# A change to a kernel

A Trainium2 kernel in raw Bass. Each change is traced through the code before it is run; then its result is given, and at the end why.

## The inputs

From the reference program:

~~~python
D_MODEL = 2048
BATCH = 1
SEQ = 256
DEPTH = 1
POOL_WIDTH = D_MODEL // 2
POOL_WINDOWS = (2, 4, 8, 16)
POOL_GROUPS = len(POOL_WINDOWS)
POOL_GROUP_DIM = POOL_WIDTH // POOL_GROUPS
SB_HEAD_DIM = 128
SB_HEADS = (D_MODEL // 2) // SB_HEAD_DIM
SB_WIDTH = SB_HEADS * SB_HEAD_DIM
N_BRANCHES = 2
IN_WIDTH = POOL_WIDTH + 3 * SB_WIDTH + N_BRANCHES * D_MODEL
D_FF = 4 * D_MODEL
Q_BLOCK = 128
N_MOD = 6
EPS = 1e-6
ATTN_WIDTH = D_MODEL // 2
ATTN_HEAD_DIM = 128
ATTN_HEADS = ATTN_WIDTH // ATTN_HEAD_DIM
DILATED_BRANCHES = ((128, 1), (512, 4), (2048, 16))
ROPE_THETA = 500000.0
ROPE_DIM = ATTN_HEAD_DIM // 4
HG_WIDTH = D_MODEL - ATTN_WIDTH
HG_EXPAND = 128
HG_HEADS = HG_WIDTH // HG_EXPAND
HG_CHUNK = 64
MIX_WIDTH = ATTN_WIDTH + HG_WIDTH
IN_COLS = 3 * ATTN_WIDTH + 4 * HG_WIDTH
D_FF_2 = 4 * D_MODEL
_drawn_inputs = setup_inputs
def setup_inputs(seed=0):
    out = dict(first_inputs(seed))
    for name, value in second_inputs(seed + 1).items():
        if name != "x":
            out[name + "_2"] = value
    return out
def setup_inputs(seed=0):
    import zlib
    import numpy as np
    out = dict(_drawn_inputs(seed))
    spreads = {}
    factors = {'norm1_w': 5.295,
     'q_norm_w': 8.0,
     'k_norm_w': 8.0,
     'pool_scale': 3.775,
     'norm1_w_2': 4.807,
     'q_norm_w_2': 8.0,
     'k_norm_w_2': 8.0,
     'attn_out_norm_w_2': 36.458,
     'hg_lb_logits_2': 8.0,
     'hg_norm_w_2': 8.0,
     'norm2_w_2': 11.031,
     'norm2_w': 3.852}
    for name, (base, spread) in spreads.items():
        noise = np.random.default_rng([zlib.crc32(name.encode()), seed]).standard_normal(out[name].shape)
        drawn = base * np.exp(spread * noise) if base else spread * noise
        out[name] = __import__('jax').numpy.asarray(drawn.astype(out[name].dtype))
    for name, factor in factors.items():
        out[name] = (out[name] * factor).astype(out[name].dtype)
    return out
~~~

## The kernel

This version passes the check below. Parts that the changes do not touch are left out, as marked.

~~~python
import math
from contextlib import ExitStack
import numpy as np
import concourse.bass as bass
from concourse import mybir
F32 = mybir.dt.float32
F32R = mybir.dt.float32r
I32 = mybir.dt.int32
ALU = mybir.AluOpType
ACT = mybir.ActivationFunctionType
AX = mybir.AxisListType.X
D = 2048
S = 256
# ... lines 14 to 16 left out
LEVELS = 7
HD = 128
INV_SQRT = float(1.0 / np.sqrt(128.0))
IN2_ORDER = [6, 8, 10, 7, 9, 11, 0, 2, 1, 3, 4, 5, 12, 13]
AUP, BUP, WO, FF, IN2, OA, OB, FG, NW = 128, 144, 160, 192, 448, 560, 576, 592, 848
POOL0 = 71
# ... lines 23 to 29 stand in the diff
GM0 = 544
PIECES = ([(n, 0, 2) for n in range(12)]
          + [(n, 0, 4) for n in range(12, 16)] + [(0, 2, 4), (1, 2, 4)]
          + [(0, 4, 6), (1, 4, 6)] + [(n, 2, 6) for n in range(2, 6)]
# ... lines 34 to 41 left out
def summed(q, part):
    return (0, 2, 3, 4)[q] + part + 1
# ... lines 44 to 47 left out
def second(ap, l):
    return ap.rearrange("p (n two h) -> p n two h", two=2, h=1 << l)[:, :, 1, :]
def packed(ap, l):
    return ap.rearrange("p (n h) -> p n h", h=1 << l)
def constants():
    i = np.arange(128)
    s, t = i[:, None], i[None, :]
    sq = {
        "ident": (s == t),
        "lt": (s < t),
        "neglt": np.where(s < t, 0.0, -BIG),
        "nge": -(s >= t).astype(np.float32),
        "nones": -np.ones((128, 128)),
        "ones": np.ones((128, 128)),
    }
    c_sq = np.concatenate([np.asarray(sq[k], np.float32) for k in CONST_SQ], 1)
    c_st = np.concatenate([np.asarray(sq[k], np.float32) for k in CONST_ST], 1)
    p = np.arange(S)
    pools = []
    for w in (2, 4, 8, 16):
        src, dst = p[:, None], p[None, :]
# ... lines 69 to 85 stand in the diff
    c = ((d >= 0) & (d <= 128)).astype(np.float32)
    for dil in (4, 16):
        c += (d >= 0) & (d % dil == 0)
    c_c = np.concatenate([c[0:128, 0:128], c[128:, :]], 1).astype(np.float32)
    c_n = np.where(c_c > 0, 0.0, -BIG).astype(np.float32)
    freq = np.float32(500000.0) ** (-(np.arange(16, dtype=np.float32) * np.float32(2.0)) / np.float32(32.0))
    c_f = np.broadcast_to(freq.astype(np.float32)[None, :], (128, 16))
    out = {"sq": c_sq, "st": c_st, "pool": c_pool, "tm": c_t, "lm": c_l, "cc": c_c, "cn": c_n, "freq": c_f}
    return {k: np.ascontiguousarray(v, dtype=np.float32) for k, v in out.items()}
def two_pi_parts(scale):
    left = [math.pi * 2 * scale]
    parts = []
    rest = 2 * math.pi
    for bits in (9, 9, 9):
# ... lines 100 to 102 left out
        parts.append(v * scale)
        rest -= v
    parts.append(float(np.float32(rest)) * scale)
    return parts
def f32(ap):
    return ap.bitcast(F32)
# ... lines 109 to 114 left out
def due(p, start, n, every, stages):
    for s in sorted(stages, reverse=True):
        i, rest = divmod(p - start - s, every)
        if rest == 0 and 0 <= i < n:
            yield i, s
# ... lines 120 to 171 left out
        self.slot, self.land, self.before = [0] * n, [0] * n, [None] * n
# ... lines 173 to 252 left out
        self.by_end, self.bank, self.ev, self.prev, self.at = {}, [], [], [], {}
# ... lines 254 to 301 left out
def program(nc, I, C, out):
# ... lines 303 to 305 left out
    with ExitStack() as ctx:
        def sb(name, shape, dt=F32, stack=ctx):
            return stack.enter_context(nc.sbuf_tensor(name, shape, dt))
        def sem(name):
            return ctx.enter_context(nc.semaphore(name))
        PS = ctx.enter_context(nc.psum_tensor("PS", [128, 8, 512], F32))
# ... lines 312 to 317 left out
        ACC = sb("ACC", [128, D])
# ... lines 319 to 330 left out
        phase = ExitStack()
# ... lines 332 to 335 left out
        phase = ExitStack()
# ... lines 337 to 343 left out
        phase = ExitStack()
# ... lines 345 to 360 left out
        phase = ExitStack()
# ... lines 362 to 364 left out
        phase = ExitStack()
        WX = sb("WX", [128, 2, 1024], F32R, phase)
        HG = sb("HG", [128, 3, 2, 1024], F32, phase)
        QK = sb("QK", [128, 3, 2, 1024], F32, phase)
        EX = sb("EX", [128, 1152], F32, phase)
        QP = sb("QP", [128, 1024], F32, phase)
# ... lines 371 to 384 stand in the diff
        CCN = sb("CCN", [128, 768], F32, phase)
        CNR = sb("CNR", [128, 384], F32R, phase)
        IR2 = sb("IR2", [128, 128], F32R, phase)
        phase.close()
        phase = ExitStack()
# ... lines 390 to 406 left out
        planes = {0: HG[:, 0], 2: HG[:, 1], 3: HG[:, 2], 1: HK[:, 0], 4: HK[:, 1]}
        K7 = KP[:, 896:1024]
# ... lines 409 to 451 left out
        s_raw = [sem(f"raw{i}_landed") for i in range(6)]
        s_c, s_sq, s_vec, s_x, s_pw = sem("c_landed"), sem("sq_landed"), sem("vec_landed"), sem("x_landed"), sem("pw_landed")
        s_gb, s_b2, s_cc, s_out = sem("gbias_landed"), sem("b2_landed"), sem("cc_landed"), sem("out_stored")
        s_cl, s_lg, s_pos = sem("cl_landed"), sem("logits_landed"), sem("pos_landed")
        s_hi, s_lo, s_ada, s_wdone = sem("w_hi"), sem("w_lo"), sem("ada_acc"), sem("w_used")
        s_ev = {"act": sem("bank_read_act"), "dve": sem("bank_read_dve")}
        s_sum, s_mod, s_g, s_diag = sem("ada_summed"), sem("mod_made"), sem("gate_made"), sem("ada_columns")
# ... lines 459 to 465 stand in the diff
        s_qsq, s_msr, s_rs, s_qkn = sem("qk_squares"), sem("qk_sums"), sem("rsqrt_step"), sem("qk_normed")
        s_stT, s_stq, s_stZ, s_stx, s_ste, s_stE, s_st3, s_stO = [sem("stick_" + x) for x in (
            "turned", "qk", "z", "softplus", "masked", "e", "a", "o")]
        s_str, s_sth, s_stl = sem("stick_constants"), sem("stick_hi"), sem("stick_lo")
        s_mg, s_mT, s_mh, s_ml = sem("merged"), sem("m_turned"), sem("m_hi"), sem("m_lo")
        s_x1, s_ssq = sem("x_added"), sem("x_squares")
        s_nd, s_nsq, s_ndg, s_nR, s_nT, s_nv, s_nh, s_nl = [sem("norm_" + x) for x in (
            "cols", "sqrt", "diagonals", "rows", "turned", "scaled", "hi", "lo")]
        s_half = sem("first_half_done")
        s_qr = sem("quarter_reduced")
# ... lines 476 to 485 stand in the diff
        s_osq, s_osr, s_on, s_hs, s_hT, s_hh, s_hl = [sem("mix_" + x) for x in (
            "squares", "sums", "normed", "gated", "turned", "hi", "lo")]
        s_asq, s_att, s_aT, s_ath, s_atl = [sem("attn_" + x) for x in ("squares", "scaled", "turned", "hi", "lo")]
        s_ccr = sem("cc_rounded")
        s_oag, s_rpn2 = sem("oa_gated"), sem("rope_products")
        order = [(0, 2), (0, 3), (0, 4), (0, 5), (1, 0), (1, 1), (1, 3), (1, 4), (1, 2), (1, 5)]
        fin, gates, cols, diags, reduced = {}, {}, {}, {}, {}
        mods = 3 * summed(3, 0)
        for b, g in order:
# ... lines 495 to 497 left out
            for n in range(4):
                tick = OA + 12 + n if by_pe else st.half_last[b, g, n // 2][0] + 3 + 2 * (n % 2)
                fin.setdefault(tick, []).append((b, g, n))
# ... lines 501 to 514 left out
        def _(e):
            e.dma_start(CS[:, 32:48], I["c"][0].rearrange("(p t) -> p t", t=16)).then_inc(s_c, 16)
            e.dma_start(CS[:, 48:64], I["c_2"][0].rearrange("(p t) -> p t", t=16)).then_inc(s_c, 16)
            for i, (kind, info, src) in enumerate(st.items):
# ... lines 519 to 532 left out
                e.dma_start(dst, src).then_inc(s_raw[st.slot[i]], 16)
# ... lines 534 to 540 left out
        def _(e):
            def mm(o, l, r, start, stop):
                return e.matmul(o, l, r, start=start, stop=stop, skip_group_check=True)
            def turn(o, i):
                return e.transpose(o, i, ident)
# ... lines 546 to 684 left out
            def stick(h, s):
                qk, e3 = QKT[:, h % 2, :], E3[:, h % 2, :]
                T, Z, O = PS[:, 4, :], PS[:, 5 + h % 2, :], PS[:, 7, :]
                kt, qt = qk[:, 256:512], qk[:, 0:256]
# ... lines 689 to 698 left out
                elif s == 2:
# ... lines 700 to 703 left out
                    mm(Z[:, 256:384], kt[:, 128:256], qt[:, 128:256], False, True).then_inc(s_stZ, 1)
                elif s == 5:
# ... lines 706 to 716 left out
                    mm(Z[:, 128:256], nones_r, low[:, 256:384], False, True).then_inc(s_stE, 1)
# ... lines 718 to 770 left out
                scaled_turn(at, 0)
                keep_on(unused, 2)
                scaled_turn(at, 1)
# ... lines 774 to 820 stand in the diff
                        e.wait_ge(s_hc, h + 1)
                    m = mm(o, A2[:, 0:128], HG[:, 1, t, hs], True, t == 0)
                    if t == 1:
                        m = mm(o, A2[:, 128:256], HG[:, 1, 0, hs], False, True)
                    m.then_inc(s_ho, 1)
            def dilated(h, s):
                b = h % 2
                hs = slice(h * 128, (h + 1) * 128)
                qk, p, pt = QT2[:, b, :], P2[:, b, :], PT2[:, b, :]
                T, Z, W, O = PS[:, 4, :], PS[:, 5, :], PS[:, 6, :], PS[:, 7, 0:256]
# ... lines 831 to 837 stand in the diff
                        for t in range(2):
                            m = turn(T[:, a * 256 + t * 128:a * 256 + t * 128 + 128], QK[:, a, t, hs])
                    m.then_inc(s_dT, 1)
                elif s == 2:
                    e.wait_ge(s_dq, h + 1)
                    if h > 0:
# ... lines 844 to 856 stand in the diff
                        e.wait_ge(s_hl, 2 if DIL0 + 2 * h + 6 < GM0 + 14 else 4)
                    turn(W[:, 0:128], p[:, 0:128])
                    turn(W[:, 128:256], p[:, 128:256])
                    turn(W[:, 256:384], p[:, 256:384]).then_inc(s_dW, 1)
                elif s == 8:
                    e.wait_ge(s_dc, h + 1)
                    if h == 0:
                        e.wait_ge(s_oo, 16)
# ... lines 865 to 868 left out
                    mm(O[:, 0:128], pt[:, 0:128], QK[:, 2, 0, hs], True, True)
                    mm(O[:, 128:256], pt[:, 128:256], QK[:, 2, 0, hs], False, False)
                    mm(O[:, 128:256], pt[:, 256:384], QK[:, 2, 1, hs], False, True).then_inc(s_dO, 1)
            def turn_hg(k):
# ... lines 873 to 883 left out
                for t in range(2):
                    m = turn(PS[:, 4 + 2 * (k % 2), t * 128:(t + 1) * 128], HG[:, 0, t, k * 128:(k + 1) * 128])
                m.then_inc(s_hT, 1)
            def turn_attn(k):
# ... lines 888 to 894 left out
                for t in range(2):
                    m = turn(PS[:, 4 + k % 4, t * 128:(t + 1) * 128], QK[:, 0, t, k * 128:(k + 1) * 128])
                m.then_inc(s_aT, 1)
            def side(p):
                if POOL0 <= p < POOL0 + 8:
                    (pool_map if (p - POOL0) % 2 else pool_mix)((p - POOL0) // 2)
                for h, s in due(p, STK0, 8, 2, (0, 2, 5, 7)):
                    stick(h, s)
                n, r = divmod(p - MIX0, 4)
                if 0 <= n < 4 and r < 2:
                    turn_mixed(4 * n + 2 * r)
                    turn_mixed(4 * n + 2 * r + 1)
# ... lines 907 to 913 stand in the diff
                if p in TURN_HG:
                    k = TURN_HG[p]
                    turn_hg(k)
# ... lines 917 to 923 left out
            for j in range(AUP):
# ... lines 925 to 931 left out
                for kk in range(2):
                    k = 2 * c + kk
                    e.wait_ge(s_al, k + 1)
# ... lines 935 to 993 left out
        def _(e):
            def af(o, i, f, **kw):
                return e.activation(o, i, f, **kw)
# ... lines 997 to 1040 left out
            def evac(q, t):
# ... lines 1042 to 1069 left out
                elif name == "in2":
                    n = IN2_ORDER[n]
                    which, half = n // 2, n % 2
# ... lines 1073 to 1125 left out
            def norm_begin(at):
# ... lines 1127 to 1140 left out
                af(rs[:, 1, :], PS[:, 7, 256:512], ACT.Copy).then_inc(s_nrc, 1)
# ... lines 1142 to 1149 left out
            def pool_copy(g):
                e.wait_ge(s_poolA, g + 1)
                af(PT[:, 2 * g:2 * g + 2, :].rearrange("p a b -> p (a b)"), PS[:, 4 + 3 * (g % 2), :], ACT.Copy).then_inc(s_poolT, 1)
            def pool_split(g):
                for c in range(2):
                    k = 2 * g + c
                    e.wait_ge(s_poolB, k + 1)
                    af(BH[:, k, :], PS[:, 5 + c, 0:256], ACT.Copy, scale=vc("pool_scale", k)).then_inc(s_bh, 1)
            def stick(h, s):
                b = h % 2
                qk, e1, e3 = QKT[:, b, :], E1[:, b, :], E3[:, b, :]
                if s == 0:
# ... lines 1162 to 1164 left out
                    if h == 0:
# ... lines 1166 to 1168 left out
                        af(IR[:, :], ident, ACT.Copy).then_inc(s_str, 1)
                    if h > 1:
                        e.wait_ge(s_stE, h - 1)
                    af(qk[:, 0:256], PS[:, 4, 0:256], ACT.Copy, scale=SM[:, 0:1]).then_inc(s_stq, 1)
                    af(qk[:, 256:512], PS[:, 4, 256:512], ACT.Copy, scale=vc("k_norm_w")).then_inc(s_stq, 1)
                elif s == 2:
# ... lines 1175 to 1177 left out
                    af(e1, PS[:, 5 + b, 0:384], ACT.Abs).then_inc(s_stx, 1)
                    e.wait_ge(s_stx, 3 * h + 1)
                    af(e1, e1, ACT.Exp, scale=-1.0).then_inc(s_stx, 1)
                    e.wait_ge(s_stx, 3 * h + 2)
                    af(e1, e1, ACT.Ln, bias=1.0).then_inc(s_stx, 1)
                elif s == 5:
                    e.wait_ge(s_stE, h + 1)
                    af(e3, PS[:, 5 + b, 0:384], ACT.Exp).then_inc(s_st3, 1)
                elif s == 7:
                    e.wait_ge(s_stO, h + 1)
                    af(BH[:, 8 + h, :], PS[:, 7, 0:256], ACT.Copy).then_inc(s_bh, 1)
            def mixed(k):
                e.wait_ge(s_mT, k + 1)
                af(AH[:, k, :], PS[:, 4 + k % 4, 0:256], ACT.Copy).then_inc(s_mh, 1)
            def hgrn(i, s):
# ... lines 1193 to 1220 stand in the diff
                af(HK[:, 1, t, half * 512:(half + 1) * 512], TS[:, t, :], ACT.Ln).then_inc(s_ln, 1)
            def rope(r):
                half, a, t = r // 4, r // 2 % 2, r % 2
                if r % 4 == 0:
                    eng, count = evac_of[bl.at["in2", 7 if half == 0 else 9]][1]
# ... lines 1226 to 1228 left out
                af(RT, QK[:, a, t, half * 512:(half + 1) * 512], ACT.Square).then_inc(s_rsq, 1)
            def dilated(h, s):
                b = h % 2
                p, pt, rr = P2[:, b, :], PT2[:, b, :], R2[:, h % 4, :]
                hs = slice(h * 128, (h + 1) * 128)
                if s == 0:
                    e.wait_ge(s_dT, h + 1)
                    if h < 2:
                        e.wait_ge(s_hp, 16)
                        e.wait_ge(s_hk, 8)
                    else:
                        e.wait_ge(s_dZ, h - 1)
                    af(QT2[:, b, :], PS[:, 4, :], ACT.Copy).then_inc(s_dq, 1)
                elif s == 3:
# ... lines 1243 to 1245 left out
                    af(p[:, 0:128], PS[:, 5, 0:128], ACT.Exp, bias=rr[:, 2:3], scale=INV_SQRT).then_inc(s_dx, 1)
                    af(p[:, 128:384], PS[:, 5, 128:384], ACT.Exp, bias=rr[:, 3:4], scale=INV_SQRT).then_inc(s_dx, 1)
                elif s == 6:
# ... lines 1249 to 1251 left out
                    af(pt, PS[:, 6, 0:384], ACT.Copy).then_inc(s_dc, 1)
                elif s == 8:
                    e.wait_ge(s_dO, h + 1)
                    e.wait_ge(s_dp, 4 * h + 4)
                    af(QK[:, 0, 0, hs], PS[:, 7, 0:128], ACT.Copy, scale=rr[:, 6:7]).then_inc(s_do, 1)
                    af(QK[:, 0, 1, hs], PS[:, 7, 128:256], ACT.Copy, scale=rr[:, 7:8]).then_inc(s_do, 1)
            def mix_squares(half, t):
# ... lines 1259 to 1265 stand in the diff
            def mix_split(k):
                e.wait_ge(s_hT, k + 1)
                af(MHI[:, k, :], PS[:, 4 + 2 * (k % 2), 0:256], ACT.Copy, scale=vc("hg_norm_w_2")).then_inc(s_hh, 1)
            def attn_squares(t):
# ... lines 1270 to 1274 left out
                af(MP[:, :], QK[:, 0, t, :], ACT.Square, accum_out=SM[:, 124 + t:125 + t]).then_inc(s_asq, 1)
            def attn_scale():
                e.wait_ge(s_rs, RSQ["attn"])
                for t in range(2):
                    af(QK[:, 0, t, :], QK[:, 0, t, :], ACT.Copy, scale=SM[:, 126 + t:127 + t]).then_inc(s_att, 1)
            def attn_split(k):
                e.wait_ge(s_aT, k + 1)
                af(AH[:, k, :], PS[:, 4 + k % 4, 0:256], ACT.Copy, scale=vc("attn_out_norm_w_2", k)).then_inc(s_ath, 1)
            def side(j):
# ... lines 1284 to 1286 left out
                if j == POOL0 + 9:
                    e.wait_ge(s_poolB, 4)
                    e.dma_start(ST, C["st"]).then_inc(s_stat, 16)
                    e.dma_start(G[:, :], I["b_ada"][0:1, 2 * D:3 * D].partition_broadcast(128)).then_inc(s_gb0, 16)
                for h, s in due(p, STK0, 8, 2, (0, 2, 5, 7)):
# ... lines 1292 to 1297 left out
                    if at <= p < at + 5:
                        norm_tile(at, p - at + 3)
                if j in (WO + 24, IN2 - 4, OB + 12):
# ... lines 1301 to 1311 stand in the diff
                        af(LB[:, i, :], QK[:, 1, 0, :], ACT.Sigmoid, scale=(1.0, -1.0)[i]).then_inc(s_lbe, 1)
                for half, at in ((0, IN2 + 16), (1, IN2 + 40)):
# ... lines 1314 to 1323 stand in the diff
                    e.wait_ge(s_cc, 32)
                    af(CNR[:, :], CCN[:, 384:768], ACT.Copy)
                    af(IR2[:, :], ident, ACT.Copy).then_inc(s_ccr, 1)
# ... lines 1327 to 1330 left out
                for r, _ in due(j, ROPE0, 8, 4, (0,)):
                    rope(r)
                for h, s in due(p, DIL0, 8, 2, (0, 3, 6, 8)):
# ... lines 1334 to 1373 left out
        def _(e):
            def tt(o, a, b, op):
                return e.tensor_tensor(o, a, b, op)
# ... lines 1377 to 1385 left out
            def item(i):
                kind, info, _ = st.items[i]
                if kind == "w":
                    j = st.j[i]
                    e.wait_ge(s_hi, j + 1)
                    tt(wl(j), raw_at(i), f32(wh(j)), ALU.subtract).then_inc(s_lo, 1)
# ... lines 1392 to 1450 left out
            def ada_made(b, g, n):
                cols_n = slice(n * 512, (n + 1) * 512)
                if (b, g) == (1, 2):
                    e.wait_ge(s_sum, summed(3, 0) + n + 1)
                    part = PS[:, 7, :]
                else:
                    e.wait_ge(s_red, reduced[b, g] + 2 * n + 2)
                    part = ACC[:, cols_n]
# ... lines 1459 to 1483 left out
            def evac(q, t):
# ... lines 1485 to 1488 left out
                if name in ("in1", "part"):
                    if bl.ev[q][t][0] == "dve":
                        part = dst = in1_home(n, t)
# ... lines 1492 to 1556 left out
                elif name == "in2":
                    m = IN2_ORDER[n]
                    which, half = m // 2, m % 2
# ... lines 1560 to 1634 left out
            def norm_begin(at):
# ... lines 1636 to 1645 left out
                for n in range(2):
# ... lines 1647 to 1649 left out
                    ts(hn[:, n, :], PS[:, 4 + 3 * n, 0:256], a_col[:, n:n + 1], b_col[:, n:n + 1],
                       ALU.mult, ALU.add).then_inc(s_nv, 1)
                    e.wait_ge(s_nv, 16 * inst + n + 1)
                    tt(lo[:, n, :], hn[:, n, :], f32(hi[:, n, :]), ALU.subtract).then_inc(s_nl, 1)
# ... lines 1654 to 1657 left out
            def pool_split(g):
                for c in range(2):
                    k = 2 * g + c
                    e.wait_ge(s_bh, k + 1)
                    stt(BL[:, k, :], PS[:, 5 + c, 0:256], vc("pool_scale", k), f32(BH[:, k, :]),
                        ALU.mult, ALU.subtract).then_inc(s_bl, 1)
# ... lines 1664 to 1669 left out
            def stick(h, s):
                b = h % 2
                e1, e2 = E1[:, b, :], E2[:, b, :]
                if s == 2:
# ... lines 1674 to 1680 left out
                    stt(e2, PS[:, 5 + b, 0:384], 0.0, e1, ALU.max, ALU.add).then_inc(s_ste, 1)
                    d = e2.rearrange("p (a t) -> p a t", t=128)[:, 0:3:2, :]
                    e.wait_ge(s_ste, 2 * h + 1)
                    tt(d, d, lt.unsqueeze(1).broadcast_to([128, 2, 128]), ALU.mult).then_inc(s_ste, 1)
                elif s == 3:
# ... lines 1686 to 1690 left out
                    tt(E2L[:, b, :], e2, f32(E2H[:, b, :]), ALU.subtract).then_inc(s_stl, 1)
                elif s == 7:
                    e.wait_ge(s_bh, 8 + h + 1)
                    tt(BL[:, 8 + h, :], PS[:, 7, 0:256], f32(BH[:, 8 + h, :]), ALU.subtract).then_inc(s_bl, 1)
            def mixed(k):
                e.wait_ge(s_mh, k + 1)
                tt(AL[:, k, :], PS[:, 4 + k % 4, 0:256], f32(AH[:, k, :]), ALU.subtract).then_inc(s_ml, 1)
# ... lines 1698 to 1735 stand in the diff
                    e.wait_ge(s_pos, 80)
                    pf = SM[:, 104:106]
                    e.tensor_copy(pf, POS[:, :]).then_inc(s_an, 1)
                    e.wait_ge(s_an, 1)
                    for t in range(2):
                        ts(ang[:, t * 16:(t + 1) * 16], CF, pf[:, t:t + 1], None, ALU.mult, None).then_inc(s_an, 1)
                elif step < 4:
                    scale = (2.0 ** 24, 2.0 ** 12, 1.0)[step - 1]
                    magic = 12582912.0
                    e.wait_ge(s_an, n)
                    ts(kk, ang, float(1.0 / (2 * np.pi * scale)), magic, ALU.mult, ALU.add).then_inc(s_an, 1)
                    e.wait_ge(s_an, n + 1)
                    ts(kk, kk, -magic, None, ALU.add, None).then_inc(s_an, 1)
                    for i, part in enumerate(two_pi_parts(scale)):
                        e.wait_ge(s_an, n + 2 + i)
                        stt(ang, kk, -part, ang, ALU.mult, ALU.add).then_inc(s_an, 1)
                else:
                    e.wait_ge(s_an, n)
                    ts(ang, ang, float(np.float32(np.pi)), -float(np.float32(np.pi)), ALU.min, ALU.max).then_inc(s_an, 1)
# ... lines 1755 to 1759 left out
                    ts(half_pi, half_pi, -1.0, float(np.pi / 2), ALU.mult, ALU.add).then_inc(s_an, 1)
            def rope(r, s):
                half, a, t = r // 4, r // 2 % 2, r % 2
                hh = slice(half * 4, half * 4 + 4)
                x = heads(QK[:, a, t, half * 512:(half + 1) * 512])
                if s == 0:
                    e.wait_ge(s_rsq, r + 1)
                    red(MS2[:, a, t, hh], heads(RT), ALU.add).then_inc(s_rms, 1)
                elif s == 3:
# ... lines 1769 to 1787 left out
                    tt(x1, p[0], p[1], ALU.subtract).then_inc(s_rp, 1)
                    tt(x2, p[2], p[3], ALU.add).then_inc(s_rp, 1)
            def dilated(h, s):
                b = h % 2
                p, rr = P2[:, b, :], R2[:, h % 4, :]
                Z = PS[:, 5, :]
                if s == 2:
# ... lines 1795 to 1797 left out
                    red(rr[:, 0:1], Z[:, 0:128], ALU.max).then_inc(s_dm, 1)
                    red(rr[:, 1:2], Z[:, 128:384], ALU.max).then_inc(s_dm, 1)
                    e.wait_ge(s_dm, 3 * h + 2)
                    ts(rr[:, 2:4], rr[:, 0:2], -INV_SQRT, None, ALU.mult, None).then_inc(s_dm, 1)
                elif s == 4:
# ... lines 1803 to 1805 left out
                    red(rr[:, 4:5], p[:, 0:128], ALU.add).then_inc(s_dp, 1)
                    red(rr[:, 5:6], p[:, 128:384], ALU.add).then_inc(s_dp, 1)
                    e.wait_ge(s_dp, 4 * h + 3)
                    e.reciprocal(rr[:, 6:8], rr[:, 4:6]).then_inc(s_dp, 1)
            def mix_sum(half, t):
                e.wait_ge(s_osq, 2 * half + t + 1)
                red(OS[:, t, half * 4:half * 4 + 4], heads(MP[:, 512 * t:512 * t + 512]), ALU.add).then_inc(s_osr, 1)
            def mix_norm(half):
                for t in range(2):
                    e.wait_ge(s_rs, RSQ["mix", 2 * half + t])
                    o = heads(HG[:, 0, t, half * 512:(half + 1) * 512])
                    tt(o, o, wide(OR[:, t, half * 4:half * 4 + 4], 128), ALU.mult).then_inc(s_on, 1)
            def mix_gate(half):
                c = slice(half * 512, (half + 1) * 512)
                e.wait_ge(s_on, 2 * half + 2)
                e.wait_ge(s_ev["dve"], evac_of[bl.at["in2", 12 + half]][1][1])
                for t in range(2):
                    tt(HG[:, 0, t, c], HG[:, 0, t, c], HG[:, 2, t, c], ALU.mult).then_inc(s_hs, 1)
            def mix_split(k):
                e.wait_ge(s_hh, k + 1)
                stt(MLO[:, k, :], PS[:, 4 + 2 * (k % 2), 0:256], vc("hg_norm_w_2"), f32(MHI[:, k, :]),
                    ALU.mult, ALU.subtract).then_inc(s_hl, 1)
            def attn_split(k):
                e.wait_ge(s_ath, k + 1)
                stt(AL[:, k, :], PS[:, 4 + k % 4, 0:256], vc("attn_out_norm_w_2", k), f32(AH[:, k, :]),
                    ALU.mult, ALU.subtract).then_inc(s_atl, 1)
            def side(j):
# ... lines 1833 to 1835 left out
                for n in range(2, 6):
                    for t in range(2):
                        if j == 2 * n + 68 + t:
                            i = 2 * (n - 2) + t + 1
                            e.wait_ge(s_qsq, i)
                            red(MS[:, n // 2 - 1, t, n % 2 * 4:n % 2 * 4 + 4], heads(TMP[:, t, :]), ALU.add).then_inc(s_msr, 1)
                if QKN0 <= j < QKN0 + 4:
                    qk_norm((j - QKN0) // 2, (j - QKN0) % 2)
                for h, s in due(p, STK0, 8, 2, (2, 3, 7)):
# ... lines 1845 to 1850 left out
                    if at <= p < at + 6:
                        norm_low(at, p - at + 2)
                    if at <= p < at + 5:
                        norm_tile(at, p - at + 3)
# ... lines 1855 to 1861 stand in the diff
                for r, s in due(j, ROPE0, 8, 4, (0, 3)):
                    rope(r, s)
                for h, s in due(p, DIL0, 8, 2, (2, 4)):
# ... lines 1865 to 1885 left out
            e.wait_ge(s_n1, 2)
            ts(SS[:, 10:12], SS[:, 8:10], 1.0 / D, EPS, ALU.mult, ALU.add).then_inc(s_n1, 1)
            for i in range(5, 7):
                item(i)
            e.wait_ge(s_n1, 4)
            e.reciprocal(SS[:, 10:12], SS[:, 10:12]).then_inc(s_n1, 1)
# ... lines 1892 to 1923 left out
        def _(e):
            steps = [0]
            def rsqrt(dst, src, n):
                w = dst.shape[-1]
                x, y, z = NT[:, 0, 0:w], NT[:, 1, 0:w], NT[:, 2, 0:w]
                def scale(o, a, s1, s2):
# ... lines 1930 to 1932 left out
                    e.tensor_scalar(o, a, s1, s2, ALU.mult, ALU.add).then_inc(s_rs, 1)
# ... lines 1934 to 1945 left out
            def ada_reduce(b, g):
                for n in range(8):
                    if n % 4 == 0:
                        e.wait_ge(s_ada, st.half_last[b, g, n // 4][1])
                    part = ACC[:, n * 256:(n + 1) * 256]
                    e.partition_all_reduce(part, part, 128, bass.bass_isa.ReduceOp.add).then_inc(s_red, 1)
            e.dma_start(SQ[:, :], C["sq"]).then_inc(s_sq, 16)
# ... lines 1953 to 1960 left out
            e.wait_ge(s_al, KT - 4)
            e.dma_start(PM, C["pool"]).then_inc(s_pw, 16)
# ... lines 1963 to 1969 left out
            ada_reduce(0, 5)
            for g in (0, 1, 3, 4):
                ada_reduce(1, g)
# ... lines 1973 to 1980 stand in the diff
                            ).then_inc(s_pos, 16)
            e.dma_start(CF, C["freq"]).then_inc(s_pos, 16)
            e.dma_start(WB[:, 0, :], I["q_norm_w_2"][0:1, :].partition_broadcast(128)).then_inc(s_pos, 16)
            e.dma_start(WB[:, 1, :], I["k_norm_w_2"][0:1, :].partition_broadcast(128)).then_inc(s_pos, 16)
            for r in range(8):
                half, a, t = r // 4, r // 2 % 2, r % 2
                hh = slice(half * 4, half * 4 + 4)
                e.wait_ge(s_rms, r + 1)
                rsqrt(RS2[:, a, t, hh], MS2[:, a, t, hh], 128)
            for m in range(4):
                half, t = m // 2, m % 2
                e.wait_ge(s_osr, m + 1)
                rsqrt(OR[:, t, half * 4:half * 4 + 4], OS[:, t, half * 4:half * 4 + 4], 128)
# ... lines 1994 to 2020 left out
~~~

## The check

Each version is built for the chip and then run in the instruction-level simulator with its race detector on. The run must end, and the outputs must be finite and agree with the reference within bounds. A version can fail by a data race, a semaphore race, a deadlock, NaN or inf, wrong values, a read of memory that it has not written, or a refusal by the build. The simulator fills memory that was never written with NaN and refuses most reads of bytes that still belong to an earlier tile.

## Change 1, to the kernel above

~~~diff
--- before.py
+++ after.py
@@ -23,7 +23,7 @@
 QKN0 = 83
 STK0 = 87
 MIX0 = 151
-HG0 = 475
+HG0 = 474
 ROPE0 = 514
 DIL0 = 541
 ANG0 = 479
@@ -69,17 +69,13 @@
         m = ((src <= dst) & (dst - src < w)) / np.minimum(p + 1, w)[None, :] - (src == dst)
         pools += [m[0:128, :], m[128:, 128:]]
     c_pool = np.concatenate(pools, 1).astype(np.float32)
-    tm, lm = [], []
+    lm = []
     for l in range(LEVELS):
         h = 1 << l
         second = (t // h) % 2 == 1
-        pre = ((t // h) * h <= s) & (s <= t)
-        suf = (t < s) & (s < (t // h + 1) * h)
-        tm.append(np.where(second, pre, suf))
         lm.append((s // (2 * h) == t // (2 * h)) & ((s // h) % 2 == 0) & second)
-    tm = tm[1:] + [tm[0], s > t, s <= t]
     lm = [(lm[0] | (s == t))] + [halves(lm[l], l)[:, :, 1, :].reshape(128, 64) for l in range(1, LEVELS)]
-    c_t = np.concatenate(tm, 1).astype(np.float32)
+    c_t = np.broadcast_to(s <= t, (128, 128)).astype(np.float32)
     c_l = np.concatenate(lm, 1).astype(np.float32)
     q, k = p[:, None], p[None, :]
     d = q - k
@@ -371,14 +367,12 @@
         KP = sb("KP", [128, 1024], F32, phase)
         CL = sb("CL", [128, 512], F32, phase)
         MP = sb("MP", [128, 1024], F32, phase)
-        XT = sb("XT", [128, 256], F32, phase)
+        XT = sb("XT", [128, 2, 384], F32, phase)
         A2 = sb("A2", [128, 256], F32, phase)
         POS = sb("POS", [128, 2], I32, phase)
         inner = ExitStack()
         HK = sb("HK", [128, 2, 2, 1024], F32, inner)
-        CT = sb("CT", [128, 1152], F32R, inner)
-        LFH = sb("LFH", [128, 128], F32R, inner)
-        LFL = sb("LFL", [128, 128], F32R, inner)
+        TRI = sb("TRI", [128, 128], F32, inner)
         inner.close()
         MHI = sb("MHI", [128, 8, S], F32R, phase)
         MLO = sb("MLO", [128, 8, S], F32R, phase)
@@ -459,7 +453,7 @@
         s_red = sem("ada_reduced")
         s_sga, s_sgb, s_stat, s_gb0 = sem("gate_a"), sem("gate_b"), sem("st_landed"), sem("first_gbias_landed")
         s_cs, s_vecT, s_vc = sem("silu_c"), sem("vec_turned"), sem("vec_copied")
-        s_n1, s_dg, s_xnT, s_xT, s_hx, s_ah, s_al = (sem("norm1_cols"), sem("norm1_diagonals"), sem("norm1_turned"), sem("norm1_xT"),
+        s_n1, s_dg, s_xnT, s_xT, s_xm, s_ah, s_al = (sem("norm1_cols"), sem("norm1_diagonals"), sem("norm1_turned"), sem("norm1_xT"),
                                                      sem("norm1_mod"), sem("a_hi"), sem("a_lo"))
         s_poolA, s_poolT, s_poolB, s_bh, s_bl = (sem("pool_mixed"), sem("pool_copied"), sem("pool_mapped"), sem("b_hi"),
                                                  sem("b_lo"))
@@ -476,10 +470,10 @@
         s_nrt = sem("norm_root")
         s_nD, s_nrc = sem("norm_scaled_turn"), sem("norm_rows_copied")
         s_fc, s_fr, s_fs, s_fl, s_fp = sem("f_low_part"), sem("f_relu"), sem("f_square"), sem("f_lo"), sem("f_gated")
-        s_ct, s_lb, s_lbe, s_gs, s_f, s_ln = (sem("ct_rounded"), sem("lb_difference"), sem("lb_made"), sem("gate_sigmoid"),
-                                              sem("forget"), sem("log_forget"))
-        s_lfh, s_lfl, s_hm, s_he, s_hq, s_hp, s_hv, s_hk, s_hc, s_ho, s_oo = [sem("hg_" + x) for x in (
-            "lf_hi", "lf_lo", "cums", "decays", "scaled", "pairs", "summed", "k7", "carry", "o", "o_copied")]
+        s_lb, s_lbe, s_gs, s_f, s_ln = (sem("lb_difference"), sem("lb_made"), sem("gate_sigmoid"),
+                                        sem("forget"), sem("log_forget"))
+        s_hm, s_hx, s_hd, s_ha, s_he, s_hq, s_hp, s_hv, s_hk, s_hc, s_ho, s_oo = [sem("hg_" + x) for x in (
+            "prefix", "copied", "differences", "distances", "decays", "scaled", "pairs", "masked", "k7", "carry", "o", "o_copied")]
         s_an, s_trig, s_rsq, s_rms, s_rpn, s_rp = [sem("rope_" + x) for x in ("angle", "trig", "squares", "sums", "normed", "turned")]
         s_dT, s_dq, s_dZ, s_dm, s_dx, s_dp, s_dW, s_dc, s_dO, s_do = [sem("dil_" + x) for x in (
             "turned", "qk", "scores", "max", "exp", "weighted", "p_turned", "p_copied", "o", "o_scaled")]
@@ -774,47 +768,32 @@
             def hgrn(i, s):
                 h, t = i // 2, i % 2
                 hs = slice(h * 128, (h + 1) * 128)
-                X7 = PS[:, 7, :]
-                if s == 1:
-                    e.wait_ge(s_lfh, i + 1)
+                if s == 0:
                     if i == 0:
-                        e.wait_ge(s_ct, 2)
+                        e.wait_ge(s_b2, 16)
                         e.wait_ge(s_nv, 32)
                     else:
-                        e.wait_ge(s_he, 4 * i)
-                    mm(PS[:, 4, :], LFH[:, :], CT[:, 0:512], True, False)
-                    e.wait_ge(s_lfl, i + 1)
-                    mm(PS[:, 4, :], LFL[:, :], CT[:, 0:512], False, True).then_inc(s_hm, 1)
-                    end = 1024 if t == 0 else 896
-                    mm(PS[:, 5, 0:end - 512], LFH[:, :], CT[:, 512:end], True, False)
-                    m = mm(PS[:, 5, 0:end - 512], LFL[:, :], CT[:, 512:end], False, t == 0)
-                    if t == 1:
-                        mm(PS[:, 5, 384:512], LFH[:, :], CT[:, 1024:1152], False, False)
-                        m = mm(PS[:, 5, 384:512], LFL[:, :], CT[:, 1024:1152], False, True)
-                    m.then_inc(s_hm, 1)
+                        e.wait_ge(s_hx, i)
+                    e.wait_ge(s_ln, 2 * (h // 4) + t + 1)
+                    mm(PS[:, 4, 0:128], HK[:, 1, t, hs], TRI[:, :], True, True)
+                    turn(PS[:, 4, 128:256], HG[:, 0, t, hs])
+                    turn(PS[:, 4, 256:384], HK[:, 0, t, hs]).then_inc(s_hm, 1)
+                elif s == 5:
+                    Z = PS[:, 5 + i % 2, :]
+                    e.wait_ge(s_hq, 5 * h + (2 if t == 0 else 5))
                     if i > 1:
-                        e.wait_ge(s_oo, i - 1)
-                    if i > 1 and t == 0:
-                        e.wait_ge(s_hc, h)
-                    turn(X7[:, 0:128], HG[:, 0, t, hs])
-                    turn(X7[:, 128:256], HK[:, 0, t, hs]).then_inc(s_hm, 1)
-                elif s == 4:
-                    e.wait_ge(s_hq, 5 * h + (2 if t == 0 else 5))
-                    if i > 0:
-                        e.wait_ge(s_hv, 8 * i - 6)
-                    mm(PS[:, 6, 0:128], KP[:, 0:128], QP[:, 768:896], True, True)
+                        e.wait_ge(s_hv, 7 * (i - 1))
+                    mm(Z[:, 0:128], KP[:, 0:128], QP[:, 768:896], True, True)
                     for l in range(1, LEVELS):
-                        o = packed(PS[:, 6, 64 + 64 * l:128 + 64 * l], l)
+                        o = packed(Z[:, 64 + 64 * l:128 + 64 * l], l)
                         m = mm(o, KP[:, l * 128:(l + 1) * 128], second(QP[:, (l - 1) * 128:l * 128], l), False, True)
                     m.then_inc(s_hp, 1)
                     if t == 1:
                         e.wait_ge(s_oo, i)
-                        mm(X7[:, 256:384], K7, QP[:, 896:1024], True, True).then_inc(s_hk, 1)
-                elif s == 7:
-                    o = X7[:, 384:512]
-                    e.wait_ge(s_hv, 8 * i + 8)
-                    if i < 15:
-                        e.wait_ge(s_he, 4 * i + 8)
+                        mm(PS[:, 7, 256:384], K7, QP[:, 896:1024], True, True).then_inc(s_hk, 1)
+                elif s == 8:
+                    o = PS[:, 7, 128 * t:128 * t + 128]
+                    e.wait_ge(s_hv, 7 * i + 7)
                     if i > 0:
                         e.wait_ge(s_oo, i)
                     if t == 1:
@@ -831,7 +810,7 @@
                 if s == 0:
                     e.wait_ge(s_rp, 8 if h < 4 else 16)
                     if h == 0:
-                        e.wait_ge(s_he, 64)
+                        e.wait_ge(s_hx, 16)
                     else:
                         e.wait_ge(s_dq, h)
                     for a in range(2):
@@ -844,13 +823,14 @@
                         e.wait_ge(s_dx, 2 * h)
                     else:
                         e.wait_ge(s_ccr, 1)
+                        e.wait_ge(s_hv, 105)
                     mm(Z[:, 0:128], qk[:, 0:128], qk[:, 256:384], True, False)
                     mm(Z[:, 128:384], qk[:, 128:256], qk[:, 256:512], False, False)
                     mm(Z[:, 0:384], IR2[:, :], CNR[:, :], False, True).then_inc(s_dZ, 1)
                 elif s == 6:
                     e.wait_ge(s_dp, 4 * h + 1)
                     if h == 0:
-                        e.wait_ge(s_hv, 128)
+                        e.wait_ge(s_hv, 112)
                     else:
                         e.wait_ge(s_dc, h)
                     if GM0 + 12 < DIL0 + 2 * h + 6:
@@ -907,7 +887,7 @@
                 for at in norms:
                     if at <= p < at + 5:
                         turn_x(at, p - at + 3)
-                for i, s in due(p, HG0, 16, 4, (1, 4, 5, 7)):
+                for i, s in due(p, HG0, 16, 4, (0, 5, 8)):
                     hgrn(i, s)
                 for h, s in due(p, DIL0, 8, 2, (0, 2, 6, 8)):
                     dilated(h, s)
@@ -1193,28 +1173,28 @@
                 h, t = i // 2, i % 2
                 hs = slice(h * 128, (h + 1) * 128)
                 if s == 0:
-                    if i > 0:
-                        e.wait_ge(s_hm, 3 * i)
-                    e.wait_ge(s_ln, 2 * (h // 4) + t + 1)
-                    af(LFH[:, :], HK[:, 1, t, hs], ACT.Copy).then_inc(s_lfh, 1)
-                elif s == 1:
-                    e.wait_ge(s_hm, 3 * i + 1)
-                    if i > 0:
-                        e.wait_ge(s_hq, 5 * ((i - 1) // 2) + (3 if i % 2 else 5))
-                    af(EX[:, 128:640], PS[:, 4, :], ACT.Exp).then_inc(s_he, 1)
-                    e.wait_ge(s_hm, 3 * i + 2)
-                    af(EX[:, 640:1152], PS[:, 5, :], ACT.Exp).then_inc(s_he, 1)
-                    af(EX[:, 0:128], PS[:, 5, 256:384], ACT.Exp, scale=-1.0).then_inc(s_he, 1)
-                    e.wait_ge(s_hm, 3 * i + 3)
-                    af(XT[:, :], PS[:, 7, 0:256], ACT.Copy).then_inc(s_he, 1)
-                elif s == 4 and t == 1:
+                    e.wait_ge(s_hm, i + 1)
+                    if i > 1:
+                        e.wait_ge(s_hq, 5 * (h - 1) + (3 if t == 0 else 5))
+                    af(XT[:, t, :], PS[:, 4, 0:384], ACT.Copy).then_inc(s_hx, 1)
+                elif s == 2:
+                    end = 1152 if t == 0 else 1024
+                    e.wait_ge(s_hd, i + 1)
+                    af(EX[:, 128:end], EX[:, 128:end], ACT.Abs).then_inc(s_ha, 1)
+                    if t == 1:
+                        af(EX[:, 1024:1152], XT[:, 1, 0:128], ACT.Exp)
+                    e.wait_ge(s_ha, 2 * i + 1)
+                    af(EX[:, 0:128], EX[:, 896:1024], ACT.Exp).then_inc(s_ha, 1)
+                    e.wait_ge(s_ha, 2 * i + 2)
+                    af(EX[:, 128:end], EX[:, 128:end], ACT.Exp, scale=-1.0).then_inc(s_he, 1)
+                elif s == 5 and t == 1:
                     e.wait_ge(s_hk, h + 1)
                     if h > 0:
                         e.wait_ge(s_ho, i - 1)
                     af(A2[:, 128:256], PS[:, 7, 256:384], ACT.Copy).then_inc(s_hc, 1)
-                elif s == 7:
+                elif s == 8:
                     e.wait_ge(s_ho, i + 1)
-                    af(HG[:, 0, t, hs], PS[:, 7, 384:512], ACT.Copy).then_inc(s_oo, 1)
+                    af(HG[:, 0, t, hs], PS[:, 7, 128 * t:128 * t + 128], ACT.Copy).then_inc(s_oo, 1)
             def log_f(half, t):
                 m = 2 * half + t
                 e.wait_ge(s_f, 4 * m + 4)
@@ -1259,7 +1239,6 @@
                 m = 2 * half + t
                 if m == 0:
                     e.wait_ge(s_oo, 16)
-                    e.wait_ge(s_hv, 128)
                 if m > 1:
                     e.wait_ge(s_osr, m - 1)
                 af(MP[:, 512 * t:512 * t + 512], HG[:, 0, t, half * 512:(half + 1) * 512], ACT.Square).then_inc(s_osq, 1)
@@ -1301,11 +1280,6 @@
                     preload_sqrt()
                 if 0 <= j - STK0 - 24 < 4:
                     first_gate(8 + j - STK0 - 24)
-                if j == IN2 + 4:
-                    e.wait_ge(s_b2, 32)
-                    af(CT[:, 0:1024], EX[:, 0:1024], ACT.Copy).then_inc(s_ct, 1)
-                if j == IN2 + 5:
-                    af(CT[:, 1024:1152], QP[:, 0:128], ACT.Copy).then_inc(s_ct, 1)
                 if j == IN2 + 8:
                     e.wait_ge(s_lb, 1)
                     for i in range(2):
@@ -1314,10 +1288,10 @@
                     for t in range(2):
                         if j == at + 2 + t:
                             log_f(half, t)
-                for i, s in due(p, HG0, 16, 4, (0, 1, 4, 7)):
+                for i, s in due(p, HG0, 16, 4, (0, 2, 5, 8)):
                     hgrn(i, s)
                 if j == HG0 + 64:
-                    e.wait_ge(s_hm, 48)
+                    e.wait_ge(s_hm, 16)
                     e.dma_start(CCN[:, 0:384], C["cc"]).then_inc(s_cc, 16)
                     e.dma_start(CCN[:, 384:768], C["cn"]).then_inc(s_cc, 16)
                 if j == DIL0:
@@ -1698,38 +1672,43 @@
             def hgrn(i, s):
                 h, t = i // 2, i % 2
                 hs = slice(h * 128, (h + 1) * 128)
-                if s == 0:
-                    e.wait_ge(s_lfh, i + 1)
-                    if i > 0:
-                        e.wait_ge(s_hm, 3 * i)
-                    tt(LFL[:, :], HK[:, 1, t, hs], f32(LFH[:, :]), ALU.subtract).then_inc(s_lfl, 1)
-                elif s == 2:
+                if s == 1:
+                    prefix = XT[:, t, 0:128]
+                    e.wait_ge(s_hx, i + 1)
+                    for l in range(LEVELS):
+                        half = 1 << l
+                        slot = (l or 7) * 128
+                        blocks = prefix.rearrange("p (n w) -> p n w", w=2 * half)
+                        middle = blocks[:, :, half - 1:half].broadcast_to([128, 64 // half, 2 * half])
+                        o = tt(EX[:, slot:slot + 128].rearrange("p (n w) -> p n w", w=2 * half), blocks, middle, ALU.subtract)
+                    if t == 0:
+                        o = tt(EX[:, 1024:1152], prefix, prefix[:, 127:128].broadcast_to([128, 128]), ALU.subtract)
+                    o.then_inc(s_hd, 1)
+                elif s == 3:
                     nq = 8 if t == 1 else 7
-                    qt = XT[:, 0:128].unsqueeze(1).broadcast_to([128, nq, 128])
-                    kt = XT[:, 128:256].unsqueeze(1).broadcast_to([128, 7, 128])
-                    e.wait_ge(s_he, 4 * i + 4)
+                    qt = XT[:, t, 128:256].unsqueeze(1).broadcast_to([128, nq, 128])
+                    kt = XT[:, t, 256:384].unsqueeze(1).broadcast_to([128, 7, 128])
+                    e.wait_ge(s_he, i + 1)
                     if i > 0:
                         e.wait_ge(s_hp, i)
                         e.wait_ge(s_hk, h)
                     tt(lv3(QP[:, 0:128 * nq]), lv3(EX[:, 128:128 + 128 * nq]), qt, ALU.mult).then_inc(s_hq, 1)
                     tt(lv3(KP[:, 0:896]), lv3(EX[:, 0:896]), kt, ALU.mult).then_inc(s_hq, 1)
                     if t == 0:
-                        tt(K7, EX[:, 1024:1152], XT[:, 128:256], ALU.mult).then_inc(s_hq, 1)
-                elif s == 4:
+                        tt(K7, EX[:, 1024:1152], XT[:, t, 256:384], ALU.mult).then_inc(s_hq, 1)
+                elif s == 5:
                     e.wait_ge(s_hp, i + 1)
                     if i == 0:
                         e.wait_ge(s_cl, 16)
-                        e.wait_ge(s_nl, 32)
                     else:
                         e.wait_ge(s_ho, i)
-                        e.wait_ge(s_hv, 8 * i)
-                    tt(A2[:, 0:128], PS[:, 6, 0:128], CL[:, 0:128], ALU.mult).then_inc(s_hv, 1)
-                    tt(MP[:, 0:384], PS[:, 6, 128:512], CL[:, 128:512], ALU.mult).then_inc(s_hv, 1)
-                elif s == 5:
+                    tt(A2[:, 0:128], PS[:, 5 + i % 2, 0:128], CL[:, 0:128], ALU.mult).then_inc(s_hv, 1)
+                elif s == 6:
                     for l in range(1, LEVELS):
-                        e.wait_ge(s_hv, 8 * i + l + 1)
-                        x = second(A2[:, 0:128], l)
-                        tt(x, x, packed(MP[:, 64 * (l - 1):64 * l], l), ALU.add).then_inc(s_hv, 1)
+                        part = slice(64 + 64 * l, 128 + 64 * l)
+                        e.wait_ge(s_hv, 7 * i + l)
+                        e.copy_predicated(second(A2[:, 0:128], l), packed(CL[:, part].bitcast(I32), l),
+                                          packed(PS[:, 5 + i % 2, part], l)).then_inc(s_hv, 1)
             def angles(step):
                 n = 3 + 6 * (step - 1)
                 if step == 0:
@@ -1855,7 +1834,7 @@
                 if j == IN2 + 6:
                     e.wait_ge(s_lg, 32)
                     tt(QK[:, 1, 0, :], QK[:, 1, 0, :], QK[:, 1, 1, :], ALU.subtract).then_inc(s_lb, 1)
-                for i, s in due(p, HG0, 16, 4, (0, 2, 4, 5)):
+                for i, s in due(p, HG0, 16, 4, (1, 3, 5, 6)):
                     hgrn(i, s)
                 for i, _ in due(j, ANG0, 5, 4, (0,)):
                     angles(i)
@@ -1973,8 +1952,7 @@
             e.wait_ge(s_ssq, 16)
             e.dma_start(QK[:, 1, 0, :], I["hg_lb_logits_2"][0:1, :].partition_broadcast(128)).then_inc(s_lg, 16)
             e.dma_start(QK[:, 1, 1, :], I["hg_lb_logits_2"][1:2, :].partition_broadcast(128)).then_inc(s_lg, 16)
-            e.dma_start(EX[:, 0:1024], C["tm"][:, 0:1024]).then_inc(s_b2, 16)
-            e.dma_start(QP[:, 0:128], C["tm"][:, 1024:1152]).then_inc(s_b2, 16)
+            e.dma_start(TRI[:, :], C["tm"][:, :]).then_inc(s_b2, 16)
             e.dma_start(CL[:, :], C["lm"]).then_inc(s_cl, 16)
             for t in range(2):
                 e.dma_start(POS[:, t:t + 1], I["positions_2"][0, t * 128:(t + 1) * 128].rearrange("(p o) -> p o", o=1)
~~~

### Trace

1. Hunks, in the diff's order.
 - `HG0` 475→474: tick of every `hgrn` stage.
 - `constants`: `tm` becomes one 128x128 matrix `s <= t`; `lm` unchanged.
 - Buffers: `XT` [128,256]→[128,2,384]; `CT`, `LFH`, `LFL` go; `TRI` [128,128] F32 arrives.
 - Semaphores: old `s_hx` ("norm1_mod") becomes `s_xm`; `s_ct`, `s_lfh`, `s_lfl` go; `s_hx`, `s_hd`, `s_ha` are new.
 - TensorE `hgrn`: stages 0, 5, 8; bank 4 holds prefix and turns, banks 5/6 the pair scores, bank 7 the outputs.
 - `dilated` waits: `s_hx` 16, `s_hv` 105, `s_hv` 112.
 - ScalarE `hgrn`: copy to `XT`, Abs, three Exps.
 - `mix_squares` loses `s_hv` 128; the `CT` copies go; the `CCN` load waits for `s_hm` 16.
 - VectorE `hgrn`: stages 1, 3, 5, 6, with subtractions and `copy_predicated`.
 - GpSimd: one load into `TRI`, `s_b2` +16.

2. Arithmetic of the prefix. `mm(PS[:, 4, 0:128], HK[:, 1, t, hs], TRI[:, :], True, True)` gives prefix[d,t] = sum over s<=t of log f. At level l the difference from column half-1 of each block is the sum from the middle to t in the second half, and minus the sum from t to the middle in the first half. Logs of forget gates are not positive, so Abs then `scale=-1.0` gives the old `pre` and `suf` decays. `slot = (l or 7) * 128` puts levels 1..6 at 128..895 and level 0 at 896, matching the removed `tm[1:] + [tm[0], ...]`. For t=0, columns 1024..1151 give |prefix - prefix[127]|, the old `s > t`. For t=1 they hold Exp(prefix), the old `s <= t`. `EX[:, 0:128]` is Exp(+|level 0|), the old inverse. The values agree.

3. Cancellation. Could differences of prefixes lose too much? A prefix near 100 has a spacing of 7.6e-6; one of thousands would cost about 1e-4. The bounds are not printed, so this leaves a small risk only.

4. `EX` on ScalarE, i=0: Abs of 128:1152 raises `s_ha` to 1; after `s_ha` >= 1, `EX[:, 0:128]` is made from 896:1024 and raises it to 2; after `s_ha` >= 2 the in-place Exp runs and raises `s_he` to 1. Each i adds two, so i=7 waits for 15 and 16, and i=15 for 31 and 32. For t=1 the Exp into 1024:1152 has no increment. Can VectorE see it unfinished? ScalarE's queue is strict FIFO by the Trainium skill's PSUM page, and two waited-for instructions follow it before `s_he` rises. That closes.

5. `EX` reuse. VectorE writes differences for i+1 after its own stage 3 of i, which waited for `s_he` i+1, so ScalarE's accesses for i are finished. ScalarE touches `EX` for i+1 only after `s_hd` i+2, raised behind stage 3 on VectorE. No open pair.

6. `XT` slots. The ScalarE copy of i waits, for i>1, for `s_hq` 5*(h-1)+3 or +5. For i=2 that is 3, all three multiplies of i=0; for i=3 it is 5; for i=15 it is 35. Readers in stages 1 and 3 of i-2 are done. ScalarE's own read of `XT[:, 1, 0:128]` follows `s_hd`, hence `s_hx`.

7. Bank 4. TensorE stage 0 of i waits for `s_hx` i, so the previous copy has left the bank; ScalarE waits for `s_hm` i+1. Three column ranges, nothing accumulates. The sources: `s_ln` 2*(h//4)+t+1 gives 1, 2 for heads 0..3 and 3, 4 for 4..7. `log_f` waits for `s_f` 4m+4, so VectorE's forget work is behind it. The evacuation lines of the q plane are left out, but its column piece comes first in `IN2_ORDER`, ahead of the forget piece. `TRI` is covered by `s_b2` 16; the old pair of loads reached exactly 32, so no other increment is in that count.

8. Banks 5/6. Stage 5 of i writes bank 5 + i%2 after `s_hv` 7(i-1): i=2 waits for 7, all reads of i=0; i=15 waits for 98, all through i=13. i=0 and 1 follow `s_nv` 32. VectorE reads after `s_hp` i+1. `dilated` writes bank 5 after `s_hv` 105 (i=14 finished) and bank 6 after 112. No collision.

9. Bank 7. The K7 product of t=1 waits for `s_oo` i; ScalarE reads it after `s_hk`; TensorE stage 8 waits for `s_hc` h+1 and `s_oo` i before writing there. The removed `s_he` wait guarded ScalarE's old read of the turns in bank 7, which are now in bank 4. `dilated` waits for `s_oo` 16. Closed.

10. `copy_predicated`. Output `second(A2[:, 0:128], l)` is [128, 64/h, h]; the mask `CL` bits read as I32 are 0 or 0x3F800000; the data is one PSUM operand. SBUF operands start at partition 0, so the quadrant rule holds. Part 64+64l runs 128:192 at l=1 to 448:512 at l=6, inside 512. Masks of the levels are disjoint, so replacing equals adding. `s_hv`: i=0 gives 1, then 2..7; the waits 7i+l and 7i+7 match.

11. `QP`/`KP`/`A2`. Stage 3 waits for `s_hp` i and `s_hk` h, so earlier readers are gone. `A2` low half waits for `s_ho` i; the high half for `s_ho` i-1. The dropped `s_nl` 32 is still implied: VectorE finishes the norm before `s_f`, on which `s_ln` and then `s_hp` rest.

12. Deadlock. For one i the chain is TensorE 4i, ScalarE 4i, VectorE 4i+1, ScalarE 4i+2, VectorE 4i+3, TensorE 4i+5, VectorE 4i+5 and 4i+6 (for odd i also ScalarE 4i+5), TensorE and ScalarE 4i+8. Backward waits point to earlier ticks: stage 3 of i needs stage 5 of i-1 at 4i+1. i=15 ends at tick 542; `dilated` h=0 at 541 needs `s_hx` 16 (tick 534), `s_hp` 16 and `s_hk` 8 (539). No cycle.

13. Aliases. `XT` moves `A2`, `POS` and `HK` up 2048 bytes. `CCN` now covers `TRI`, and its load waits for `s_hm` 16, the last read of `TRI`. `MHI` and `MLO` together cover exactly `HK`. `CNR` and `IR2` follow at `DIL0`. The `TRI` and `POS` loads now land earlier or elsewhere than before, over earlier phases whose buffers are left out; the load follows `s_ssq` 16, but the norm may still be running there. Not decidable from the printed lines.

14. The rename. Does any left-out line still use `s_hx` for the first norm? If so, step 7's wait for `s_hx` i would pass early. No hunk renames a use, and no printed line uses the old meaning, so the name appears unused; that cannot be proved. Removed semaphores likewise have no printed users left.

15. Weighing. Every printed wait count, bank and shape closes. The riskiest new access is TensorE's rewrite of bank 4 each iteration against ScalarE's copy, closed by `e.wait_ge(s_hx, i)`. The remaining doubts are the early `TRI` load over older buffers and the renamed semaphore, both on unseen lines. The forecast is a pass.

Verdict before the run: it passes the check (chance of passing: 69 in 100).

### Result

The version passed the check. It also gave the right result on a Trainium2 chip.

## Why change 1 passed

A near version failed with a data race:

~~~text
PsumBankConflict: PSUM bank conflict (core 0): PE WRITE(PS) and the earlier Activation READ(PS) both use PSUM bank 4, partitions 0-31, and nothing orders them: the earlier instruction is Activation instruction #896 and engine PE is only synchronized with Activation instructions through #893.
Prior Instruction I-18796 : ACT Activation wait:S[hg_scaled]>=3 out=[dt.float32@XT_set:[[768, 128], [1, 384]]] in=[dt.float32@PS_set+2048:[[4096, 128], [1, 384]], 0, 1, 0] func=ActivationFunctionType.Copy  update:S[hg_copied]++1
[cut]
~~~

From that version to this one:

~~~diff
--- before.py
+++ after.py
@@ -790,12 +790,11 @@
                     m.then_inc(s_hp, 1)
                     if t == 1:
-                        if h > 0:
-                            e.wait_ge(s_hc, h)
-                        mm(PS[:, 4, 384:512], K7, QP[:, 896:1024], True, True).then_inc(s_hk, 1)
+                        e.wait_ge(s_oo, i)
+                        mm(PS[:, 7, 256:384], K7, QP[:, 896:1024], True, True).then_inc(s_hk, 1)
                 elif s == 8:
                     o = PS[:, 7, 128 * t:128 * t + 128]
                     e.wait_ge(s_hv, 7 * i + 7)
-                    if i > 1:
-                        e.wait_ge(s_oo, i - 1)
+                    if i > 0:
+                        e.wait_ge(s_oo, i)
                     if t == 1:
                         e.wait_ge(s_hc, h + 1)
@@ -813,5 +812,4 @@
                     if h == 0:
                         e.wait_ge(s_hx, 16)
-                        e.wait_ge(s_hc, 8)
                     else:
                         e.wait_ge(s_dq, h)
@@ -1194,5 +1192,5 @@
                     if h > 0:
                         e.wait_ge(s_ho, i - 1)
-                    af(A2[:, 128:256], PS[:, 4, 384:512], ACT.Copy).then_inc(s_hc, 1)
+                    af(A2[:, 128:256], PS[:, 7, 256:384], ACT.Copy).then_inc(s_hc, 1)
                 elif s == 8:
                     e.wait_ge(s_ho, i + 1)
~~~

The place easiest to break is the score product with `K7` at stage 5 of odd i. It runs on TensorE while ScalarE may already be copying the next turns out of bank 4. Here it writes `PS[:, 7, 256:384]` after `e.wait_ge(s_oo, i)`, so ScalarE's previous output copy has left bank 7. ScalarE's read of that product finishes before TensorE's stage 8 of odd i writes the bank, by `e.wait_ge(s_hc, h + 1)`. Bank 4 keeps one writer stage, guarded by `e.wait_ge(s_hx, i)`.

The near version wrote the product to `PS[:, 4, 384:512]`. The message's Activation is the copy to `XT` that waits for `hg_scaled` 3, which is i=2. The write is not named; likely it is the product of i=1. For h=0 it had no `s_hc` wait, and its `s_hq` wait of 5 does not imply that copy. Disjoint columns do not help: the Trainium skill's PSUM page says two engines on one bank and quadrant at once collide, and the message's `PsumBankConflict` line names only the bank and partitions 0-31, not columns.

The near version's stage 8 waited only for `s_oo` i-1. For even i above 0 the printed order still covers the output copy of i-1: on ScalarE it precedes the `XT` copy of i+1, whose `s_hx` VectorE awaits in stage 1 of i+1, ahead of the stage 6 that raises `s_hv` to 7i+7. Here `e.wait_ge(s_oo, i)` states that order directly.

The trace in hindsight. Step 9 decided it, closing the K7 product in bank 7 by `s_oo` i and `s_hc` h+1; step 7 closed bank 4 by `s_hx` i. The recounted waits hold: 35 for `s_hq` at i=15, 98 for `s_hv` at i=15, ticks 534, 539 and 542. Steps 13 and 14 rested on left-out lines: the older buffers under `TRI`, and any remaining user of the old `s_hx`. Step 3 left the size of the prefixes open. For these inputs the pass, on the simulator and on the chip, shows no failure from them. Step 15 named the bank 4 rewrite, the same bank in which the near version failed.

To carry over. When a matmul output moves into free columns of a PSUM bank, check that TensorE is ordered after every other engine's outstanding access to that bank in the same quadrants, including the next iteration's copy, since disjoint columns do not separate them.
